# A change to a kernel

A Trainium2 kernel in raw Bass. Each change is traced through the code before it is run; then its result is given, and at the end why.

## The inputs

From the reference program:

~~~python
D_MODEL = 1024
BATCH = 1
SEQ = 1024
DEPTH = 2
DEC_BATCH = 8
DEC_SEQ = 16
PAST_LEN = 512
CHUNK = 64
N_ATTN_LAYERS = (DEPTH + 1) // 2
N_SSM_LAYERS = DEPTH // 2
EPS = 1e-6
F32 = jnp.float32
A_HEADS = 8
A_KV_HEADS = 2
A_GROUP = A_HEADS // A_KV_HEADS
HEAD_DIM = 64
A_WIDTH = A_HEADS * HEAD_DIM
KV_WIDTH = A_KV_HEADS * HEAD_DIM
WINDOW = 128
BAND_CHUNKS = WINDOW // CHUNK
ROPE_DIM = HEAD_DIM // 4
ROPE_THETA = 500000.0
ATTN_SCALE = HEAD_DIM ** -0.5
WIN_CACHE = min(WINDOW, PAST_LEN)
WIN_PROMPT = min(WINDOW, SEQ)
B_WIDTH = D_MODEL // 2
B_CONV = 3
AB_IN = A_WIDTH + 2 * KV_WIDTH + 3 * B_WIDTH
AB_OUT_IN = A_WIDTH + B_WIDTH
SSM_INNER = 2 * D_MODEL
SSM_HEADDIM = 64
SSM_HEADS = SSM_INNER // SSM_HEADDIM
SSM_GROUPS = 4
SSM_HPG = SSM_HEADS // SSM_GROUPS
SSM_STATE = 128
SSM_CONV = 4
SSM_GN = SSM_GROUPS * SSM_STATE
SSM_CONV_CH = SSM_INNER + 2 * SSM_GN
SSM_IN = 2 * SSM_INNER + 2 * SSM_GN + SSM_HEADS
D_FF = -(-8 * D_MODEL // (3 * 256)) * 256
def setup_inputs(seed: int = 0) -> dict:
    key = jax.random.key(seed)
    ks = jax.random.split(key, 26)
    NA, NS = N_ATTN_LAYERS, N_SSM_LAYERS
    def nrm(k, shape, scale):
        return jax.random.normal(k, shape, F32) * scale
    dt0 = jnp.exp(jax.random.uniform(ks[20], (NS, SSM_HEADS), F32, math.log(1e-3), math.log(1e-1)))
    return {
        'x_prompt': nrm(ks[0], (BATCH, SEQ, D_MODEL), 1.0),
        'x_sample': nrm(ks[1], (DEC_BATCH, DEC_SEQ, D_MODEL), 1.0),
        'cache_attn_k': nrm(ks[2], (NA, DEC_BATCH, WIN_CACHE, A_KV_HEADS, HEAD_DIM), 1.0),
        'cache_attn_v': nrm(ks[3], (NA, DEC_BATCH, WIN_CACHE, A_KV_HEADS, HEAD_DIM), 1.0),
        'state_sconv': nrm(ks[4], (NA, DEC_BATCH, B_CONV - 1, B_WIDTH), 1.0),
        'state_ssm_conv': nrm(ks[5], (NS, DEC_BATCH, SSM_CONV - 1, SSM_CONV_CH), 1.0),
        'state_ssm': nrm(ks[6], (NS, DEC_BATCH, SSM_HEADS, SSM_HEADDIM, SSM_STATE), 0.1),
        'norm_g': 1.0 + nrm(ks[7], (DEPTH, 4, D_MODEL), 0.05),
        'ab_w_in': nrm(ks[8], (NA, D_MODEL, AB_IN), D_MODEL ** -0.5),
        'ab_w_out': nrm(ks[9], (NA, AB_OUT_IN, D_MODEL), AB_OUT_IN ** -0.5),
        'attn_sinks': nrm(ks[10], (NA, A_HEADS), 0.5),
        'sconv_w': nrm(ks[11], (NA, B_CONV, B_WIDTH), B_CONV ** -0.5),
        'ssm_w_in': nrm(ks[12], (NS, D_MODEL, SSM_IN), D_MODEL ** -0.5),
        'ssm_conv_w': nrm(ks[13], (NS, SSM_CONV, SSM_CONV_CH), SSM_CONV ** -0.5),
        'ssm_conv_b': nrm(ks[14], (NS, SSM_CONV_CH), 0.02),
        'ssm_dt_bias': dt0 + jnp.log(-jnp.expm1(-dt0)),
        'ssm_a_log': jnp.log(jax.random.uniform(ks[15], (NS, SSM_HEADS), F32, 1.0, 16.0)),
        'ssm_d': 1.0 + nrm(ks[16], (NS, SSM_HEADS), 0.1),
        'ssm_norm_g': 1.0 + nrm(ks[17], (NS, SSM_INNER), 0.05),
        'ssm_w_out': nrm(ks[18], (NS, SSM_INNER, D_MODEL), SSM_INNER ** -0.5),
        'ffn_w_gate': nrm(ks[19], (DEPTH, D_MODEL, D_FF), D_MODEL ** -0.5),
        'ffn_w_up': nrm(ks[21], (DEPTH, D_MODEL, D_FF), D_MODEL ** -0.5),
        'ffn_w_down': nrm(ks[22], (DEPTH, D_FF, D_MODEL), D_FF ** -0.5),
    }
def setup_inputs(seed=0):
    import zlib
    import numpy as np
    out = dict(_drawn_inputs(seed))
    spreads = {}
    factors = {'attn_sinks': 8.0}
    for name, (base, spread) in spreads.items():
        noise = np.random.default_rng([zlib.crc32(name.encode()), seed]).standard_normal(out[name].shape)
        drawn = base * np.exp(spread * noise) if base else spread * noise
        out[name] = __import__('jax').numpy.asarray(drawn.astype(out[name].dtype))
    for name, factor in factors.items():
        out[name] = (out[name] * factor).astype(out[name].dtype)
    return out
~~~

## The kernel

This version passes the check below. Parts that the changes do not touch are left out, as marked.

~~~python
from contextlib import ExitStack
import numpy as np
import concourse.bass as bass
from concourse import mybir
F32, F16 = mybir.dt.float32, mybir.dt.float16
AF = mybir.ActivationFunctionType
ALU = mybir.AluOpType
AX_X = mybir.AxisListType.X
ds = bass.ds
P = 128
D, SEQ, STREAMS, STEP = 1024, 1024, 8, 16
T = SEQ + STREAMS * STEP
TT = T // P
BLOCKS, BW = 3, T // 3
BT = TT // BLOCKS
KD = D // P
HEADS, GROUP, HD, CHUNK = 8, 4, 64, 64
PAST = 512
ROPE = HD // 4
DFF = 2816
FT = DFF // P
DOWN_K = FT // 2
SG, SHPG, SHD, SN = 4, 8, 64, 128
SHEADS = SG * SHPG
GW = SHPG * SHD
UNIT = KD * P
WSCALE = 64.0
# ... lines 28 to 33 left out
class Core:
    def __init__(self, nc, ctx, segments):
        self.nc, self.ctx = nc, ctx
# ... lines 37 to 39 left out
        for w, _ in segments:
# ... lines 41 to 48 left out
        self.x_stored = self.sem("x_stored")
        self.x_stores = 0
        self.kv_stored = self.sem("kv_stored")
        self.stage_sems = []
    def sbuf(self, name, shape, dtype, ctx=None):
        return (ctx or self.ctx).enter_context(self.nc.sbuf_tensor(name, shape, dtype))
    def psum(self, name, shape, ctx):
        return ctx.enter_context(self.nc.psum_tensor(name, shape, F32))
    def sem(self, name):
        self.stage_sems.append(self.nc.alloc_semaphore(name))
        return self.stage_sems[-1]
# ... lines 60 to 66 left out
    def load_weights(self, sp, u, i=0):
# ... lines 68 to 76 left out
    def split_hi(self, act, u, i=0, acc=None, acc_value=None):
# ... lines 78 to 83 left out
        self.nc.scalar.activation(self.w_hi[:, u % 2, 0:cols], self.w_raw[:, u % 2, 0:cols], AF.Copy,
                                  scale=WSCALE).then_inc(self.w_hi_ready, 1)
    def split_lo(self, dve, u, i=0, acc=None, acc_value=None):
# ... lines 87 to 95 left out
    def weights_split(self, pe, u, i=0):
        pe.wait_ge(self.w_hi_ready, u + 1 + 2 * i)
        pe.wait_ge(self.w_lo_ready, u + 1 + 2 * i)
    def multiply(self, out, u, k_tiles, x_hi, x_lo, k0, cols, first, last, tile_ready=None):
        for k in range(k_tiles):
            if tile_ready is not None:
                tile_ready(k)
            wh = self.w_hi[:, u % 2, k * P:(k + 1) * P]
            wl = self.w_lo[:, u % 2, k * P:(k + 1) * P]
            xh, xl = x_hi[:, k0 + k, cols], x_lo[:, k0 + k, cols]
            self.nc.tensor.matmul(out, wh, xh, start=(first and k == 0), stop=False)
            self.nc.tensor.matmul(out, wh, xl, start=False, stop=False)
            mm = self.nc.tensor.matmul(out, wl, xh, start=False, stop=(last and k == k_tiles - 1))
        return mm
def blk(b):
    return slice(b * BW, (b + 1) * BW)
def run(engine, n, body):
    body(0, True, n == 1)
    if n > 3:
        with engine.Fori(1, n - 1) as i:
            body(i, False, False)
    else:
        for i in range(1, n - 1):
            body(i, False, False)
    if n > 1:
        body(n - 1, False, True)
# ... lines 122 to 129 left out
def split_u(c, eng, split, s, u, i, last, acc, per=BLOCKS):
# ... lines 131 to 135 left out
class Rms:
    def __init__(self, c, ctx, tag, banks, blocks):
        self.c, self.banks = c, banks
        self.nth = {b: n + 1 for n, b in enumerate(blocks)}
        self.sum_ready, self.root_ready, self.inv_ready, self.spread_ready = (
            c.sem(f"{tag}_{x}") for x in ("sum_ready", "root_ready", "inv_ready", "spread_ready"))
        self.root = c.sbuf(tag + "_root", [P, len(blocks), BT], F32, ctx)
        self.inv = c.sbuf(tag + "_inv", [P, len(blocks), BT], F32, ctx)
    def sums(self, pe, b):
        for k, t in enumerate(tiles_of(b)):
            mm = pe.matmul(self.banks[b][:, BW + k:BW + k + 1], self.c.acc[:, t * P:(t + 1) * P],
                           self.c.ones[:, 0:1], start=True, stop=True)
        mm.then_inc(self.sum_ready, 1)
    def roots(self, act, b):
        act.wait_ge(self.sum_ready, self.nth[b])
        self.c.nc.scalar.activation(self.root[:, self.nth[b] - 1, :], self.banks[b][:, BW:BW + BT], AF.Sqrt,
                                    bias=self.c.eps[:, 0:1], scale=MODEL_SCALE).then_inc(self.root_ready, 1)
    def inverses(self, dve, b):
        dve.wait_ge(self.root_ready, self.nth[b])
        n = self.nth[b] - 1
        self.c.nc.vector.reciprocal(self.inv[:, n, :], self.root[:, n, :]).then_inc(self.inv_ready, 1)
    def spread(self, pe, b):
        pe.wait_ge(self.inv_ready, self.nth[b])
        for k in range(BT):
            mm = pe.matmul(self.banks[b][:, k * P:(k + 1) * P],
                           self.inv[:, self.nth[b] - 1, k:k + 1].to_broadcast([P, P]), self.c.ident,
                           start=True, stop=True)
        mm.then_inc(self.spread_ready, 1)
def tiles_of(b):
    return range(BT * b, BT * (b + 1))
class Lead:
    def __init__(self, c, ctx, tag, post, pre, x_in, x_out, banks, bufs, pool_lo=5, early=False, tail=False):
        self.c, self.post, self.pre, self.x_in, self.x_out, self.pool_lo = c, post, pre, x_in, x_out, pool_lo
        self.early, self.tail = early, tail
        blocks = list(range(BLOCKS))
        self.res = [] if not post else RES_EARLY if tail else blocks[len(RES_EARLY):] if early else blocks
        self.squares = SQ_EARLY if tail else [] if not pre else blocks[len(SQ_EARLY):] if early else blocks
        self.pool_x = not pre
        self.xr, self.sq, self.h = bufs
        self.slots = self.xr.shape[1] if post else 0
        self.ring = self.sq.shape[1]
        self.x_loaded = [[c.sem(f"{tag}_x_loaded{b}{k}") for k in range(2)] for b in range(BLOCKS)]
# ... lines 178 to 187 left out
    def x_done(self, engine, tiles):
        if self.pool_x:
            engine.wait_ge(self.x_ready, (tiles + 1) // 2)
            if tiles > 1:
                engine.wait_ge(self.x_pool, tiles // 2)
        else:
            engine.wait_ge(self.x_ready, tiles)
    def load_x(self, sp, n):
        b, half = self.res[n], KD // 2
# ... lines 197 to 201 left out
    def store_x(self, sp, n):
        half = KD // 2
# ... lines 204 to 208 left out
    def sync(self, sp, between=None):
        if not self.post:
            half = KD // 2
            for b in range(BLOCKS):
                for k in range(2):
                    rows = slice(k * half, (k + 1) * half)
                    sp.dma_start(self.c.y[:, rows, blk(b)], self.x_in[:, rows, blk(b)]
                                 ).then_inc(self.x_loaded[b][k], 16)
                between(b)
            return
        for n in range(len(self.res)):
            self.load_x(sp, n)
        for n in range(len(self.res)):
            self.store_x(sp, n)
    def sync_end(self, sp):
        if self.post:
            sp.wait_ge(self.c.x_stored, 16 * self.c.x_stores)
    def tensor(self, pe, work=None):
# ... lines 227 to 257 left out
    def sums(self, pe, b):
        if b in self.squares:
            pe.wait_ge(self.sum_done, (KD - 1) * (self.squares.index(b) + 1))
        self.rms_x.sums(pe, b)
    def tile_ready(self, pe, b):
        def wait(k):
            if k < self.pool_lo:
                pe.wait_ge(self.lo_pool, self.pool_lo * b + k + 1)
            else:
                pe.wait_ge(self.lo_dve, (KD - self.pool_lo) * b + k - self.pool_lo + 1)
        return wait
# ... lines 269 to 282 left out
    def residual(self, dve, b, tiles):
# ... lines 284 to 286 left out
        def scale(j):
            y = c.y[:, j, blk(b)]
            v.scalar_tensor_tensor(y, y, c.gain(*self.post, j), self.rms_y.banks[b][:, 0:BW],
                                   ALU.mult, ALU.mult).then_inc(self.scaled, 1)
# ... lines 291 to 303 left out
    def vector(self, dve, between=None):
# ... lines 305 to 314 left out
        def finish(b):
# ... lines 316 to 325 left out
            for j in range(self.pool_lo, KD):
                dve.wait_ge(self.hi_ready, KD * b + j + 1)
# ... lines 328 to 338 left out
    def square(self, act, b, tiles):
# ... lines 340 to 342 left out
        for j in tiles:
            if self.post and b in self.res:
                self.x_done(act, KD * self.res.index(b) + j + 1)
            elif not self.post:
                act.wait_ge(self.x_loaded[b][2 * j // KD], 16)
            n = (KD - 1) * self.squares.index(b) + j - 1
            if j and n >= self.ring:
                act.wait_ge(self.sum_done, n - self.ring + 1)
            out = self.sq[:, n % self.ring] if j else c.acc[:, blk(b)]
            self.c.nc.scalar.activation(out, c.y[:, j, blk(b)], AF.Square).then_inc(self.sq_ready, 1)
    def scalar(self, act, between=None):
        a, c = self.c.nc.scalar, self.c
        def root(b):
            self.rms_x.roots(act, b)
        def finish(b):
            for j in range(KD):
                act.wait_ge(self.h_ready, KD * b + j + 1)
                a.copy(c.x_hi[:, j, blk(b)], self.h[:, j]).then_inc(self.hi_ready, 1)
        if self.early and self.pre:
            root(0)
        for b in self.res:
            self.rms_y.roots(act, b)
        if self.pre:
            self.in_turn(lambda b, tiles: self.square(act, b, tiles), root, finish, between)
    def add_x_pool(self, pool, b):
        n, c = self.res.index(b), self.c
        for j in range(1, KD, 2):
            pool.wait_ge(self.x_loaded[b][2 * j // KD], 16)
            pool.wait_ge(self.scaled, KD * n + j + 1)
            y = c.y[:, j, blk(b)]
            c.nc.gpsimd.tensor_tensor(y, y, self.xr[:, n % self.slots, j], ALU.add).then_inc(self.x_pool, 1)
    def add_squares(self, pool, b, tiles):
        for j in tiles if b in self.squares else ():
            if j:
                i = self.squares.index(b)
                n = (KD - 1) * i + j - 1
                pool.wait_ge(self.sq_ready, KD * i + j + 1)
                if n:
                    pool.wait_ge(self.sum_done, n)
                acc = self.c.acc[:, blk(b)]
                self.c.nc.gpsimd.tensor_tensor(acc, acc, self.sq[:, n % self.ring], ALU.add).then_inc(self.sum_done, 1)
    def gpsimd(self, pool):
        g, c = self.c.nc.gpsimd, self.c
        def finish(b):
            for j in range(self.pool_lo):
                pool.wait_ge(self.hi_ready, KD * b + j + 1)
                g.tensor_tensor(c.x_lo[:, j, blk(b)], self.h[:, j], c.x_hi[:, j, blk(b)], ALU.subtract
                                ).then_inc(self.lo_pool, 1)
        if self.pre:
            self.in_turn(lambda b, tiles: self.add_squares(pool, b, tiles), lambda b: None, finish)
# ... lines 393 to 398 stand in the diff
    return xr, c.sbuf(tag + "_sq", [P, ring, BW], F32, ctx), c.sbuf(tag + "_h", [P, KD, BW], F32, ctx) if h else None
def stage_qkv(c, a, s):
    nc, n, rot = c.nc, 6, 5
    with ExitStack() as ctx:
        tables = c.sbuf("rope_tables", [P, 2, T], F32, ctx)
        raw = c.sbuf("qkv_raw", [P, 3, BW], F32, ctx)
        part = c.sbuf("rope_parts", [P, 2, 2, BW], F32, ctx)
        bank = [c.psum(f"qkv{b}", [P, 512], ctx) for b in range(3)]
        swapped = [c.psum(f"swapped{b}", [P, 512], ctx) for b in range(3)]
        lead = Lead(c, ctx, "n0_lead", None, (0, 0), a["x"], None, swapped,
                    lead_buffers(c, ctx, "n0", 0), pool_lo=2)
        tables_loaded = c.sem("tables_loaded")
        consts_loaded, eps_set = c.sem("consts_loaded"), c.sem("eps_set")
        acc_ready, raw_ready, swap_ready, v_ready = (c.sem(x) for x in
                                                     ("qkv_acc", "qkv_raw_ready", "qkv_swapped", "v_ready"))
        cos_done, sin_done, rope_done = c.sem("rope_cos"), c.sem("rope_sin"), c.sem("rope_done")
        block = ctx.enter_context(nc.Block())
        def q_parts(j, b):
            lo, hi = b * BW // CHUNK, min((b + 1) * BW, SEQ) // CHUNK
            parts = [(c.q_prompt[:, lo:hi, j, :], 0, (hi - lo) * CHUNK)]
            if b == BLOCKS - 1:
                parts.append((c.q_stream[:, :, j, :], (hi - lo) * CHUNK, BW))
            return parts
        @block.sync
        def _(sp):
# ... lines 424 to 430 left out
            lead.sync(sp, constants_and_weights)
# ... lines 432 to 442 left out
        def _(pe):
# ... lines 444 to 449 left out
            def first_unit(b, part, hook):
                if part == 0:
                    c.multiply(bank[b][:, 0:BW], s, KD, c.x_hi, c.x_lo, 0, blk(b), True, True, hook
                               ).then_inc(acc_ready, 1)
# ... lines 454 to 458 left out
            for j in range(1, n):
                c.weights_split(pe, s + j)
                for b in range(BLOCKS):
                    m = 3 * j + b
                    pe.wait_ge(raw_ready, m - 2)
                    c.multiply(bank[b][:, 0:BW], s + j, KD, c.x_hi, c.x_lo, 0, blk(b), True, True
                               ).then_inc(acc_ready, 1)
# ... lines 466 to 468 left out
        def _(act):
# ... lines 470 to 484 left out
        def _(dve):
# ... lines 486 to 511 left out
        def _(pool):
# ... lines 513 to 522 left out
def stage_mixer(c, a, s):
    nc = c.nc
    scale = HD ** -0.5
# ... lines 526 to 528 left out
    with ExitStack() as ctx:
# ... lines 530 to 545 left out
        v_ready, v_copied, o_ready, out_ready, hi_ready, lo_ready = (
# ... lines 547 to 549 left out
        gate = c.sbuf("gate_c", [P, T], F32, ctx)
# ... lines 551 to 553 left out
        bank = [c.psum(f"cv{b}", [P, 512], ctx) for b in range(2)]
        hist_loaded, zeroed, taps_loaded = c.sem("shist_loaded"), c.sem("shist_zeroed"), c.sem("staps_loaded")
        acc_ready, gate_ready, u_ready, tap_done, gated_ready, gated_hi, gated_lo = (
# ... lines 557 to 565 left out
        def shape(step):
# ... lines 567 to 577 left out
        def _(sp):
# ... lines 579 to 597 left out
        def _(pe):
            def front(i):
# ... lines 600 to 606 left out
                for g in range(2):
                    half = slice(64 * g, 64 * g + 64)
# ... lines 609 to 642 left out
            def times_values(i):
# ... lines 644 to 650 left out
                for g in range(2):
                    half = slice(64 * g, 64 * g + 64)
# ... lines 653 to 682 left out
        def _(dve):
# ... lines 684 to 758 left out
            def products_read(ms):
                for m in ms:
                    j, kind, b = products[m]
                    src = bank[m % 2]
                    lo, hi = b * BW, min((b + 1) * BW, SEQ)
# ... lines 764 to 800 left out
        def _(act):
# ... lines 802 to 852 left out
        def _(pool):
# ... lines 854 to 870 left out
def stage_project_y(c, tag, s, per, k_tiles, x_hi, x_lo, post, x_in, x_out):
    nc = c.nc
    steps = KD * per // 2
    tiles = 2 // per
    end = s + KD * per
    with ExitStack() as ctx:
        sq = c.sbuf(tag + "_sq", [P, 3, BW], F32, ctx)
        bank = [c.psum(f"{tag}{b}", [P, 512], ctx) for b in range(3)]
        last_bank = bank if per == 2 else [c.psum(f"{tag}_last{b}", [P, 512], ctx) for b in range(3)]
        early = Lead(c, ctx, tag + "_tail", post, None, x_in, x_out,
                     [c.psum(f"{tag}_tail{b}", [P, 512], ctx) for b in RES_EARLY],
                     lead_buffers(c, ctx, tag + "_tail", 1, 2, False), tail=True)
        acc_ready, y_ready, sq_ready, sum_done = (c.sem(f"{tag}_{x}") for x in ("acc", "y", "sq", "sum"))
        block = ctx.enter_context(nc.Block())
        @block.sync
        def _(sp):
# ... lines 887 to 894 left out
        def _(pe):
# ... lines 896 to 912 left out
            def body(i, first, last):
# ... lines 914 to 928 left out
        def _(act):
# ... lines 930 to 946 left out
            def body(i, first, last):
# ... lines 948 to 950 left out
                for j in range(2):
                    if per == 1 or j == 1:
                        t = j if per == 1 else 0
                        for b in range(BLOCKS):
                            m = 3 * t + b
                            act.wait_ge(acc_ready, 3 * j + b + 1 + 6 * i)
                            nc.scalar.mul(c.y[:, ds(tiles * i + t, 1), blk(b)], bank[b][:, 0:BW].unsqueeze(1),
                                          1 / WSCALE).then_inc(y_ready, 1)
                            if not (first and m < 3):
                                act.wait_ge(sum_done, m - 2 + 3 * tiles * i)
                            nc.scalar.activation(sq[:, b, :], bank[b][:, 0:BW], AF.Square, scale=1 / WSCALE
                                                 ).then_inc(sq_ready, 1)
# ... lines 963 to 965 left out
        def _(dve):
            def last_step(i):
                def add(b):
                    for t in range(tiles):
                        n = 3 * tiles * i + tiles * b + t
                        dve.wait_ge(sq_ready, n + 1)
                        dve.wait_ge(sum_done, n)
                        nc.vector.tensor_tensor(c.acc[:, blk(b)], c.acc[:, blk(b)], sq[:, n % 3, :], ALU.add
                                                ).then_inc(sum_done, 1)
                add(0)
                early.rms_y.inverses(dve, 0)
                dve.wait_ge(y_ready, 3 * tiles * i + tiles)
# ... lines 978 to 985 left out
            def body(i, first, last):
# ... lines 987 to 989 left out
                for j in range(2):
                    if per == 1 or j == 1:
                        t = j if per == 1 else 0
                        for b in range(BLOCKS):
                            m = 3 * t + b
                            dve.wait_ge(sq_ready, m + 1 + 3 * tiles * i)
                            if first and t == 0:
                                nc.vector.tensor_copy(c.acc[:, blk(b)], sq[:, b, :]).then_inc(sum_done, 1)
                            else:
                                dve.wait_ge(sum_done, m - 2 + 3 * tiles * i)
                                nc.vector.tensor_tensor(c.acc[:, blk(b)], c.acc[:, blk(b)], sq[:, b, :], ALU.add
                                                        ).then_inc(sum_done, 1)
                    split_u(c, dve, c.split_lo, s, s + j, i, False, acc_ready)
            run(dve, steps, body)
        @block.gpsimd
        def _(pool):
            early.add_x_pool(pool, 0)
            early.add_squares(pool, 0, range(KD))
            early.add_x_pool(pool, 1)
def stage_final(c, a, x_in):
    with ExitStack() as ctx:
        banks = [c.psum(f"end_spread{b}", [P, 512], ctx) for b in range(BLOCKS)]
        lead = Lead(c, ctx, "end", (1, 3), None, x_in, a["y_out"], banks, lead_buffers(c, ctx, "end", 1), early=True)
        block = ctx.enter_context(c.nc.Block())
        @block.sync
        def _(sp):
            lead.sync(sp)
            lead.sync_end(sp)
        @block.tensor
        def _(pe):
            lead.tensor(pe)
        @block.scalar
        def _(act):
            lead.scalar(act)
        @block.vector
        def _(dve):
            lead.vector(dve)
        @block.gpsimd
        def _(pool):
            lead.gpsimd(pool)
# ... lines 1030 to 1054 stand in the diff
            load_ring(c, sp, s, s + 2 * FT)
# ... lines 1056 to 1114 stand in the diff
        mid_lo = c.sbuf(tag + "_mid_lo", [P, FT, T], F16, ctx)
        stage_gate_up(c, tag + "_gu", s, mid_hi, mid_lo, (layer, 1), (layer, 2), x_in, x_mid, early)
        c.end_stage()
        stage_project_y(c, tag + "_dn", s + 2 * FT, 2, DOWN_K, mid_hi, mid_lo, (layer, 3), x_mid, x_out)
        c.end_stage()
class SSM:
    def __init__(self, c, ctx):
        shape = [P, TT, SHEADS]
        self.dt, self.ea, self.dend = (c.sbuf("ssm_" + n, shape, F32, ctx) for n in ("dt", "ea", "dend"))
        self.chunk_decay = c.sbuf("ssm_chunk_decay", [P, SEQ // P, SHEADS], F32, ctx)
        self.stream_decay = c.sbuf("ssm_stream_decay", [P, STREAMS, SHEADS], F32, ctx)
        self.d = c.sbuf("ssm_d", [P, SHEADS], F32, ctx)
        self.da_hi, self.da_lo = (c.sbuf("ssm_" + n, shape, F16, ctx) for n in ("da_hi", "da_lo"))
        self.tri_strict = c.sbuf("ssm_tri_strict", [P, P], F16, ctx)
class Dt:
    def __init__(self, c, s, m, banks, mem, work):
        self.c, self.s, self.m = c, s, m
        self.rows_loaded, self.acc_ready, self.sums_ready = c.sem("ssm_rows_loaded"), c.sem("dt_acc"), c.sem("dt_sums")
        self.neg_abs, self.exp_done, self.u_ready, self.ln_done, self.da_ready, self.a_ready = (
            c.sem("dt_" + x) for x in ("neg_abs", "exp", "u", "ln", "da", "a"))
        self.da_split, self.step, self.diff_ready, self.decays = (
            c.sem("dt_" + x) for x in ("da_split", "step", "diff", "decays"))
        self.ps_dt, self.ps_cum, self.ps_tot, self.ps_str = banks
        self.work = work[:, 0:6 * TT * SHEADS].rearrange("p (k n) -> p k n", k=6)
        ends = np.cumsum([0, TT * SHEADS, STREAMS * SHEADS, SHEADS, 3 * SHEADS]).tolist()
        dta, by_s, self.neg_a, rows = (mem[:, lo:hi] for lo, hi in zip(ends, ends[1:]))
        self.dta = dta.rearrange("p (t h) -> p t h", t=TT)
        self.by_s = by_s.rearrange("p (t h) -> p t h", t=STREAMS)
        self.rows = rows.rearrange("p (k h) -> p k h", k=3)
    def flat(self, t):
        return t[:, :, :].rearrange("p a b -> p (a b)")
    def w(self, k):
        return self.work[:, k, :]
    def project(self, pe, b, ready):
# ... lines 1149 to 1151 left out
        for t in tiles_of(b):
# ... lines 1153 to 1159 left out
            if t == TT - 1:
                mm.then_inc(self.acc_ready, 1)
    def sums(self, pe):
        c, n, np_ = self.c, TT * SHEADS, SEQ // P * SHEADS
        pe.wait_ge(self.da_ready, 2)
        da = self.flat(self.dta)
        pe.matmul(self.ps_cum[:, 0:np_], c.tri_incl, da[:, 0:np_], start=True, stop=True)
        pe.matmul(self.ps_cum[:, np_:n], c.tri_block, da[:, np_:n], start=True, stop=True)
        pe.matmul(self.ps_tot[:, 0:np_], c.ones, da[:, 0:np_], start=True, stop=True)
        pe.matmul(self.ps_tot[:, np_:n], c.block_ones, da[:, np_:n], start=True, stop=True)
        pe.matmul(self.ps_str[:, 0:STREAMS * SHEADS], c.ones, self.flat(self.by_s), start=True, stop=True
                  ).then_inc(self.sums_ready, 1)
    def vector_start(self, dve):
        v, c, n = self.c.nc.vector, self.c, TT * SHEADS
        dve.wait_ge(self.rows_loaded, 16)
        dve.wait_ge(self.acc_ready, 1)
        bias = self.rows[:, 0, :].unsqueeze(1).to_broadcast([P, TT, SHEADS])
        v.scalar_tensor_tensor(self.w(0).rearrange("p (a b) -> p a b", a=TT),
                               self.ps_dt[:, 0:n].rearrange("p (a b) -> p a b", a=TT), 1 / WSCALE, bias,
                               ALU.mult, ALU.add).then_inc(self.step, 1)
        dve.wait_ge(self.step, 1)
        v.tensor_scalar(self.w(1), self.w(0), -1.0, None, ALU.mult).then_inc(self.step, 1)
# ... lines 1182 to 1185 left out
        v.tensor_scalar(self.w(3), self.w(2), 1.0, None, ALU.add).then_inc(self.u_ready, 1)
# ... lines 1187 to 1236 left out
def stage_ssm(c, a, s, m, x_in, x_out):
# ... lines 1238 to 1240 left out
    with ExitStack() as ctx:
# ... lines 1242 to 1257 left out
        sq = flat[:, 0:3 * BW].rearrange("p (b n) -> p b n", b=3)
        SLOTS = 4
# ... lines 1260 to 1266 left out
        early = g_parts[:, :, :, :].rearrange("p a j t -> p (a j t)").bitcast(F32)
        lead = Lead(c, ctx, "dt_lead", (0, 3), (1, 0), x_in, x_out, conv_bank,
# ... lines 1269 to 1274 left out
        sem = lambda name: c.sem("ss_" + name)
# ... lines 1276 to 1295 left out
        def wait_ge(engine, semaphore, value):
            if not isinstance(value, int) or value > 0:
                engine.wait_ge(semaphore, value)
        def each_group(engine, body, end=None):
# ... lines 1300 to 1322 left out
        ring = [(k + 1) % SLOTS for k in range(STREAMS)]
# ... lines 1324 to 1335 left out
        def _(sp):
# ... lines 1337 to 1386 left out
        def _(pe):
# ... lines 1388 to 1559 left out
            def split(g, j, z=None):
                u = turn_base(g) + j
                wait_ge(act, c.w_loaded[u % 2], 16 * (u // 2 + 1) + 16 * (n_units // 2) * g)
                if z is not None:
                    wait_ge(act, z_ready, TT * g)
                    q = 2 * z
                    out = wz_hi[:, q:q + 2, :].rearrange("p a b -> p (a b)")
                else:
                    out = c.w_hi[:, u % 2, 0:UNIT]
                nc.scalar.activation(out, c.w_raw[:, u % 2, 0:UNIT], AF.Copy, scale=WSCALE
                                     ).then_inc(c.w_hi_ready, 1)
# ... lines 1571 to 1589 left out
            def silu(g, j):
                wait_ge(act, tap_done, 8 * (j + 1) + 8 * n_conv * g)
                nc.scalar.activation(xbc[:, j, :], xbc[:, j, :], AF.Silu, bias=bias[:, ds(n_conv * g + j, 1)]
                                     ).then_inc(xbc_ready, 1)
# ... lines 1594 to 1695 left out
            def split(g, j, z=None):
                u = turn_base(g) + j
                wait_ge(dve, c.w_hi_ready, u + 1 + n_units * g)
                if z is not None:
                    q = 2 * z
                    hi, lo = (w[:, q:q + 2, :].rearrange("p a b -> p (a b)") for w in (wz_hi, wz_lo))
                    wait_ge(dve, z_ready, TT * g)
                else:
                    hi, lo = c.w_hi[:, u % 2, 0:UNIT], c.w_lo[:, u % 2, 0:UNIT]
                v_.scalar_tensor_tensor(lo, c.w_raw[:, u % 2, 0:UNIT], WSCALE, hi, ALU.mult, ALU.subtract
                                        ).then_inc(c.w_lo_ready, 1)
# ... lines 1707 to 1799 left out
            def add_square(n):
                b = n % 3
                dve.wait_ge(ysq_ready, n + 1)
                if n < 3:
                    ins = v_.tensor_copy(c.acc[:, blk(b)], sq[:, b, :])
                else:
                    dve.wait_ge(ysum_done, n - 2)
                    ins = v_.tensor_tensor(c.acc[:, blk(b)], c.acc[:, blk(b)], sq[:, b, :], ALU.add)
                ins.then_inc(ysum_done, 1)
# ... lines 1809 to 1975 left out
        c.x_hi, c.x_lo = c.sbuf("x_hi", [P, KD, T], F16), c.sbuf("x_lo", [P, KD, T], F16)
        c.y = c.sbuf("y", [P, KD, T], F32)
        c.acc = c.sbuf("acc", [P, T], F32)
# ... lines 1979 to 1984 left out
        c.gain = lambda layer, which, j: c.gains[:, (layer * 4 + which) * KD + j:(layer * 4 + which) * KD + j + 1]
# ... lines 1986 to 2026 left out
    half = ROPE // 2
# ... lines 2028 to 2043 left out
    lead = w.shape[:-1]
# ... lines 2045 to 2091 left out
    rows = np.stack([i["ssm_dt_bias"][0], i["ssm_a_log"][0], i["ssm_d"][0]])
# ... lines 2093 to 2111 left out
    sp = r["new_state_prompt"].T.reshape(1, 1, SHEADS, SHD, SN)
# ... lines 2113 to 2127 left out
~~~

## The check

Each version is built for the chip and then run in the instruction-level simulator with its race detector on. The run must end, and the outputs must be finite and agree with the reference within bounds. A version can fail by a data race, a semaphore race, a deadlock, NaN or inf, wrong values, a read of memory that it has not written, or a refusal by the build. The simulator fills memory that was never written with NaN and refuses most reads of bytes that still belong to an earlier tile.

## Change 1, to the kernel above

~~~diff
--- before.py
+++ after.py
@@ -393,6 +393,189 @@
             return
         for b in self.res:
             self.add_x_pool(pool, b)
+class Start:
+    def __init__(self, c, ctx, tag, post, pre, x_in, x_out, y_banks, x_banks, bufs, early, pool_tiles):
+        self.c, self.post, self.pre, self.x_in, self.x_out = c, post, pre, x_in, x_out
+        self.early, self.pool_tiles = early, pool_tiles
+        self.res = [2] if early else list(range(BLOCKS))
+        self.squares = [1, 2] if early else list(range(BLOCKS))
+        self.xr, self.sq = bufs
+        self.slots, self.ring = self.xr.shape[1], self.sq.shape[1]
+        self.x_loaded = [[c.sem(f"{tag}_x_loaded{b}{k}") for k in range(2)] for b in range(BLOCKS)]
+        self.rms_y = Rms(c, ctx, tag + "_post", y_banks, self.res)
+        self.rms_x = Rms(c, ctx, tag + "_pre", x_banks, range(BLOCKS))
+        self.scaled, self.x_ready, self.x_pool = (
+            c.sem(f"{tag}_{x}") for x in ("scaled", "x_ready", "x_pool"))
+        self.sq_ready, self.sum_done, self.hi_ready, self.lo_ready, self.factor_ready = (
+            c.sem(f"{tag}_{x}") for x in ("sq", "sum", "hi", "lo", "factor"))
+    def x_done(self, engine, b, tiles):
+        if b not in self.res:
+            return
+        n = self.res.index(b)
+        on_pool = sum(j in self.pool_tiles for j in range(tiles))
+        if tiles > on_pool:
+            engine.wait_ge(self.x_ready, (KD - len(self.pool_tiles)) * n + tiles - on_pool)
+        if on_pool:
+            engine.wait_ge(self.x_pool, len(self.pool_tiles) * n + on_pool)
+    def sync(self, sp):
+        half = KD // 2
+        for n, b in enumerate(self.res):
+            for k in range(2):
+                if n >= self.slots:
+                    self.x_done(sp, self.res[n - self.slots], half * (k + 1))
+                rows = slice(k * half, (k + 1) * half)
+                sp.dma_start(self.xr[:, n % self.slots, rows], self.x_in[:, rows, blk(b)]).then_inc(self.x_loaded[b][k], 16)
+        for b in self.res:
+            for k in range(2):
+                self.x_done(sp, b, half * (k + 1))
+                rows = slice(k * half, (k + 1) * half)
+                sp.dma_start(self.x_out[:, rows, blk(b)], self.c.y[:, rows, blk(b)]).then_inc(self.c.x_stored, 16)
+                self.c.x_stores += 1
+    def sync_end(self, sp):
+        sp.wait_ge(self.c.x_stored, 16 * self.c.x_stores)
+    def sums(self, pe, b):
+        if b in self.squares:
+            pe.wait_ge(self.sum_done, (KD - 1) * (self.squares.index(b) + 1))
+        if b > 1:
+            pe.wait_ge(self.factor_ready, b - 1)
+        self.rms_x.sums(pe, b)
+    def tile_ready(self, pe, b):
+        def wait(k):
+            pe.wait_ge(self.lo_ready, KD * b + k + 1)
+        return wait
+    def tensor(self, pe, work):
+        if self.early:
+            self.rms_y.sums(pe, 2)
+            self.sums(pe, 0)
+            self.rms_y.spread(pe, 2)
+            self.rms_x.spread(pe, 0)
+        else:
+            for b in self.res:
+                self.rms_y.sums(pe, b)
+            self.rms_y.spread(pe, 0)
+        for b in range(BLOCKS):
+            work(b, 0, self.tile_ready(pe, b))
+            if not self.early and b + 1 < BLOCKS:
+                self.rms_y.spread(pe, b + 1)
+            work(b, 1, None)
+            if b + 1 < BLOCKS:
+                n = b + 1 if self.early else b
+                self.sums(pe, n)
+                if b or not self.early:
+                    self.rms_x.spread(pe, n)
+    def tensor_last(self, pe, part):
+        if part == 0:
+            self.sums(pe, 2)
+        else:
+            self.rms_x.spread(pe, 2)
+    def residual(self, dve, b, j):
+        v, c, n = self.c.nc.vector, self.c, self.res.index(b)
+        if j < KD:
+            y = c.y[:, j, blk(b)]
+            v.scalar_tensor_tensor(y, y, c.gain(*self.post, j), self.rms_y.banks[b][:, 0:BW], ALU.mult, ALU.mult
+                                   ).then_inc(self.scaled, 1)
+        if j and j - 1 not in self.pool_tiles:
+            y = c.y[:, j - 1, blk(b)]
+            dve.wait_ge(self.x_loaded[b][2 * (j - 1) // KD], 16)
+            dve.wait_ge(self.scaled, KD * n + j)
+            v.tensor_tensor(y, y, self.xr[:, n % self.slots, j - 1], ALU.add).then_inc(self.x_ready, 1)
+    def part_lo(self, dve, b, j):
+        c = self.c
+        dve.wait_ge(self.hi_ready, KD * b + j + 1)
+        if b in self.res and j in self.pool_tiles:
+            self.x_done(dve, b, j + 1)
+        c.nc.vector.scalar_tensor_tensor(c.x_lo[:, j, blk(b)], c.y[:, j, blk(b)], c.gain(*self.pre, j),
+                                         c.x_hi[:, j, blk(b)], ALU.mult, ALU.subtract).then_inc(self.lo_ready, 1)
+    def factor(self, dve, b):
+        c = self.c
+        dve.wait_ge(self.rms_x.spread_ready, b + 1)
+        c.nc.vector.tensor_scalar(c.acc[:, blk(b)], self.rms_x.banks[b][:, 0:BW], 1 / WSCALE, None, ALU.mult
+                                  ).then_inc(self.factor_ready, 1)
+    def vector(self, dve):
+        if self.early:
+            for j in range(4):
+                self.part_lo(dve, 0, j)
+            self.rms_y.inverses(dve, 2)
+            self.rms_x.inverses(dve, 0)
+            for j in range(4, KD):
+                self.part_lo(dve, 0, j)
+            self.factor(dve, 0)
+            for j in range(KD):
+                self.part_lo(dve, 1, j)
+            self.block_in(dve, 2)
+            self.rms_x.inverses(dve, 1)
+            self.factor(dve, 1)
+            return
+        for b in self.res:
+            self.rms_y.inverses(dve, b)
+        for b in self.res:
+            self.block_in(dve, b)
+            if b:
+                self.rms_x.inverses(dve, b - 1)
+                self.factor(dve, b - 1)
+    def block_in(self, dve, b):
+        dve.wait_ge(self.rms_y.spread_ready, self.rms_y.nth[b])
+        for j in range(KD + 3):
+            if j <= KD:
+                self.residual(dve, b, j)
+            if j >= 3:
+                self.part_lo(dve, b, j - 3)
+    def vector_last(self, dve):
+        self.rms_x.inverses(dve, 2)
+        self.factor(dve, 2)
+    def part_hi(self, act, b, j):
+        c = self.c
+        self.x_done(act, b, j + 1)
+        c.nc.scalar.activation(c.x_hi[:, j, blk(b)], c.y[:, j, blk(b)], AF.Copy, scale=c.gain(*self.pre, j)
+                               ).then_inc(self.hi_ready, 1)
+    def square(self, act, b, j):
+        c = self.c
+        n = (KD - 1) * self.squares.index(b) + j - 1
+        if j and n >= self.ring:
+            act.wait_ge(self.sum_done, n - self.ring + 1)
+        out = self.sq[:, n % self.ring] if j else c.acc[:, blk(b)]
+        c.nc.scalar.activation(out, c.y[:, j, blk(b)], AF.Square).then_inc(self.sq_ready, 1)
+    def scalar(self, act):
+        if self.early:
+            for j in range(4):
+                self.part_hi(act, 0, j)
+            self.rms_y.roots(act, 2)
+            self.rms_x.roots(act, 0)
+            for j in range(4, KD):
+                self.part_hi(act, 0, j)
+        else:
+            for b in self.res:
+                self.rms_y.roots(act, b)
+        for b in self.squares:
+            for j in range(KD):
+                self.part_hi(act, b, j)
+                if b == 2 and j == 4:
+                    self.rms_x.roots(act, 1)
+                if not self.early and b == 1 and j == 4:
+                    self.rms_x.roots(act, 0)
+                self.square(act, b, j)
+    def scalar_last(self, act):
+        self.rms_x.roots(act, 2)
+    def add_square(self, pool, b, j):
+        i = self.squares.index(b)
+        n = (KD - 1) * i + j - 1
+        pool.wait_ge(self.sq_ready, KD * i + j + 1)
+        if n:
+            pool.wait_ge(self.sum_done, n)
+        acc = self.c.acc[:, blk(b)]
+        self.c.nc.gpsimd.tensor_tensor(acc, acc, self.sq[:, n % self.ring], ALU.add).then_inc(self.sum_done, 1)
+    def gpsimd(self, pool):
+        c = self.c
+        for b in self.squares:
+            for j in range(KD):
+                if b in self.res and j in self.pool_tiles:
+                    n = self.res.index(b)
+                    y = c.y[:, j, blk(b)]
+                    pool.wait_ge(self.x_loaded[b][2 * j // KD], 16)
+                    pool.wait_ge(self.scaled, KD * n + j + 1)
+                    c.nc.gpsimd.tensor_tensor(y, y, self.xr[:, n % self.slots, j], ALU.add).then_inc(self.x_pool, 1)
+                if j:
+                    self.add_square(pool, b, j)
 RES_EARLY, SQ_EARLY = [0, 1], [0]
 def lead_buffers(c, ctx, tag, slots=2, ring=4, h=True):
     xr = c.sbuf(tag + "_xr", [P, slots, KD, BW], F32, ctx) if slots else None
@@ -1030,25 +1213,31 @@
 def stage_gate_up(c, tag, s, mid_hi, mid_lo, post, pre, x_in, x_out, early):
     nc = c.nc
     with ExitStack() as ctx:
-        sil = c.sbuf(tag + "_silu", [P, 3, BW], F32, ctx)
+        gate = c.sbuf(tag + "_gate", [P, 3, BW], F32, ctx)
         mid = c.sbuf(tag + "_mid", [P, 3, BW], F32, ctx)
-        bank = [c.psum(f"{tag}{b}", [P, 512], ctx) for b in range(6)]
+        bank = [c.psum(f"{tag}{b}", [P, 512], ctx) for b in range(8)]
         late_hi, late_lo = (x[:, FT - 18:FT, :].rearrange("p j t -> p (j t)").bitcast(F32) for x in (mid_hi, mid_lo))
         xr = late_hi[:, 0:2 * KD * BW].rearrange("p (a j t) -> p a j t", a=2, j=KD)
         sq = late_lo[:, 0:4 * BW].rearrange("p (k t) -> p k t", k=4)
-        h = late_lo[:, 4 * BW:(4 + KD) * BW].rearrange("p (j t) -> p j t", j=KD)
-        lead = Lead(c, ctx, tag + "_lead", post, pre, x_in, x_out, bank[3:6], (xr, sq, h), 4 if early else 5,
-                    early)
-        acc_ready, sil_ready, mid_ready, hi_ready, lo_ready = (
-            c.sem(f"{tag}_{x}") for x in ("acc", "sil", "mid", "hi", "lo"))
+        lead = Start(c, ctx, tag + "_lead", post, pre, x_in, x_out, bank[3:6], [bank[6], bank[7], bank[6]], (xr, sq), early,
+                     (1, 3, 5) if early else (3, 6))
+        acc_ready, scaled, sil_ready, gate_ready, mid_ready, hi_ready, lo_ready = (
+            c.sem(f"{tag}_{x}") for x in ("acc", "scaled", "sil", "gate", "mid", "hi", "lo"))
         block = ctx.enter_context(nc.Block())
-        def acc_at(first, j, b):
-            return 2 * b + j + 1 if first else 3 * j + b + 1
-        def split_next(eng, split, j, i, first, last):
-            if first:
-                split(eng, s + j + 2, 0, acc_ready, 5 + j)
+        LEADING = 2
+        def acc_at(i, leading, j, b):
+            return (2 * b + j if leading else 3 * j + b) + 1 + 6 * i
+        def split_next(eng, split, j, i, leading, last):
+            if leading:
+                split(eng, s + 2 * i + j + 2, 0, acc_ready, 6 * i + 5 + j)
             else:
                 split_u(c, eng, split, s, s + j, i, last, acc_ready)
+        def each_step(engine, body):
+            for i in range(LEADING):
+                body(i, True, False)
+            with engine.Fori(LEADING, FT - 1) as i:
+                body(i, False, False)
+            body(FT - 1, False, True)
         @block.sync
         def _(sp):
             lead.sync(sp)
@@ -1056,59 +1245,87 @@
             lead.sync_end(sp)
         @block.tensor
         def _(pe):
+            def product(i, j, b, hook=None):
+                if not (isinstance(i, int) and i == 0):
+                    pe.wait_ge((scaled, mid_ready)[j], b - 2 + 3 * i)
+                c.multiply(bank[3 * j + b][:, 0:BW], s + j, KD, c.x_hi, c.x_lo, 0, blk(b), True, True, hook
+                           ).then_inc(acc_ready, 1)
             def first_step(b, j, hook):
                 c.weights_split(pe, s + j)
-                c.multiply(bank[3 * j + b][:, 0:BW], s + j, KD, c.x_hi, c.x_lo, 0, blk(b), True, True, hook
-                           ).then_inc(acc_ready, 1)
-            def body(i, first, last):
-                if first:
+                product(0, j, b, hook)
+            def body(i, leading, last):
+                if leading and i == 0:
                     lead.tensor(pe, first_step)
-                    return
-                for j, used in enumerate((sil_ready, mid_ready)):
-                    c.weights_split(pe, s + j, i)
+                elif leading:
                     for b in range(BLOCKS):
-                        pe.wait_ge(used, b - 2 + 3 * i)
-                        c.multiply(bank[3 * j + b][:, 0:BW], s + j, KD, c.x_hi, c.x_lo, 0, blk(b), True, True
-                                   ).then_inc(acc_ready, 1)
-            run(pe, FT, body)
+                        for j in range(2):
+                            c.weights_split(pe, s + j, i)
+                            product(i, j, b)
+                            if b == 0 and j == 1:
+                                lead.tensor_last(pe, 0)
+                            if b == 1 and j == 0:
+                                lead.tensor_last(pe, 1)
+                else:
+                    for j in range(2):
+                        c.weights_split(pe, s + j, i)
+                        for b in range(BLOCKS):
+                            product(i, j, b)
+            each_step(pe, body)
         @block.scalar
         def _(act):
             lead.scalar(act)
-            def body(i, first, last):
+            def body(i, leading, last):
                 for b in range(BLOCKS):
-                    act.wait_ge(acc_ready, acc_at(first, 0, b) + 6 * i)
-                    if not first:
-                        act.wait_ge(mid_ready, b - 2 + 3 * i)
-                    nc.scalar.activation(sil[:, b, :], bank[b][:, 0:BW], AF.Silu, scale=1 / WSCALE
-                                         ).then_inc(sil_ready, 1)
-                split_next(act, c.split_hi, 0, i, first, last)
+                    if leading and i == 0 and b == 2:
+                        lead.scalar_last(act)
+                    act.wait_ge(scaled, b + 1 + 3 * i)
+                    nc.scalar.activation(gate[:, b, :], gate[:, b, :], AF.Silu).then_inc(sil_ready, 1)
+                split_next(act, c.split_hi, 0, i, leading, last)
                 for b in range(BLOCKS):
                     act.wait_ge(mid_ready, b + 1 + 3 * i)
                     nc.scalar.copy(mid_hi[:, ds(i, 1), blk(b)], mid[:, b, :].unsqueeze(1)).then_inc(hi_ready, 1)
-                split_next(act, c.split_hi, 1, i, first, last)
-            run(act, FT, body)
+                split_next(act, c.split_hi, 1, i, leading, last)
+            each_step(act, body)
         @block.vector
         def _(dve):
             lead.vector(dve)
-            def body(i, first, last):
-                split_next(dve, c.split_lo, 0, i, first, last)
+            def scale(i, leading, b):
+                dve.wait_ge(acc_ready, acc_at(i, leading, 0, b))
+                if leading:
+                    dve.wait_ge(lead.factor_ready, b + 1)
+                if not (isinstance(i, int) and i == 0):
+                    dve.wait_ge(mid_ready, b - 2 + 3 * i)
+                nc.vector.tensor_tensor(gate[:, b, :], bank[b][:, 0:BW], c.acc[:, blk(b)], ALU.mult).then_inc(scaled, 1)
+            def combine(i, leading, b):
+                dve.wait_ge(acc_ready, acc_at(i, leading, 1, b))
+                dve.wait_ge(gate_ready, b + 1 + 3 * i)
+                if not (isinstance(i, int) and i == 0):
+                    dve.wait_ge(lo_ready, b - 2 + 3 * i)
+                nc.vector.tensor_tensor(mid[:, b, :], bank[3 + b][:, 0:BW], gate[:, b, :], ALU.mult).then_inc(mid_ready, 1)
+            def body(i, leading, last):
                 for b in range(BLOCKS):
-                    dve.wait_ge(acc_ready, acc_at(first, 1, b) + 6 * i)
-                    dve.wait_ge(sil_ready, b + 1 + 3 * i)
-                    if not first:
-                        dve.wait_ge(lo_ready, b - 2 + 3 * i)
-                    nc.vector.scalar_tensor_tensor(mid[:, b, :], bank[3 + b][:, 0:BW], 1 / WSCALE, sil[:, b, :],
-                                                   ALU.mult, ALU.mult).then_inc(mid_ready, 1)
-                split_next(dve, c.split_lo, 1, i, first, last)
-            run(dve, FT, body)
+                    if leading and i == 0 and b == 2:
+                        lead.vector_last(dve)
+                    scale(i, leading, b)
+                split_next(dve, c.split_lo, 0, i, leading, last)
+                for b in range(BLOCKS):
+                    combine(i, leading, b)
+                split_next(dve, c.split_lo, 1, i, leading, last)
+            each_step(dve, body)
         @block.gpsimd
         def _(pool):
             lead.gpsimd(pool)
-            with pool.Fori(0, FT) as i:
+            def body(i):
+                for b in range(BLOCKS):
+                    pool.wait_ge(sil_ready, b + 1 + 3 * i)
+                    nc.gpsimd.tensor_tensor(gate[:, b, :], gate[:, b, :], c.acc[:, blk(b)], ALU.mult
+                                            ).then_inc(gate_ready, 1)
                 for b in range(BLOCKS):
                     pool.wait_ge(hi_ready, b + 1 + 3 * i)
                     nc.gpsimd.tensor_tensor(mid_lo[:, ds(i, 1), blk(b)], mid[:, b, :].unsqueeze(1),
                                             mid_hi[:, ds(i, 1), blk(b)], ALU.subtract).then_inc(lo_ready, 1)
+            with pool.Fori(0, FT) as i:
+                body(i)
 def feed_forward(c, tag, s, layer, x_in, x_mid, x_out, early):
     with ExitStack() as ctx:
         mid_hi = c.sbuf(tag + "_mid_hi", [P, FT, T], F16, ctx)
~~~

### Trace

1. Hunks in order.
- Hunk 1 adds class `Start`. It has `rms_y` on `y_banks`, `rms_x` on `x_banks`, and semaphores `scaled`, `x_ready`, `x_pool`, `sq`, `sum`, `hi`, `lo`, `factor`. It writes `c.x_hi`, `c.x_lo` and `c.y`, and it overwrites `c.acc` with the scaled spread factor.
- Hunk 2, set-up: `sil` becomes `gate` with the same shape, `bank` grows from 6 to 8, and `h` is dropped. `rms_y` uses banks 3 to 5 and `rms_x` uses banks 6, 7, 6. New semaphores are `scaled` and `gate_ready`, and two leading steps replace the single first step.
- Hunk 3 rewrites the PE, ACT, DVE and Pool bodies. PE runs `tensor_last` inside step 1, ACT and DVE run `scalar_last` and `vector_last` inside step 0 before block 2, and Pool multiplies `gate` by `c.acc`.

2. Shapes and space. T = 1152, BW = 384 and BT = 3, so `sums` writes columns 384 to 386 of a 512-column bank and `spread` writes columns 0 to 383. Eight banks of 512 fp32 are exactly the eight PSUM banks of 2 KiB per partition given by the Trainium skill's PSUM page. SBUF does not grow in the printed lines.

3. Operands. Pool's new `tensor_tensor` touches only `gate` and `c.acc`, both in SBUF. DVE's `scale` and `combine` take one PSUM input each. `part_hi` passes a `[P, 1]` gain as scale. All are legal.

4. Are `c.acc` reads of the post-norm finished before `square` overwrites it? With `early` false, ACT runs `self.rms_y.roots(act, b)` for all three blocks first, waiting `sum_ready` 1, 2, 3. With `early` true, only block 2 needs the post-norm and `rms_y.roots(act, 2)` precedes its square. `factor` waits for `spread_ready`, which PE reaches only after that block's `sums`. This closes.

5. Does `bank[3]` get product (0, j=1) while DVE still reads the post-norm spread there? `work(0, 0, ...)` waits `lo_ready` up to 8. `part_lo(b, 7)` waits `hi_ready` 8, which follows `x_done`, which follows `scaled`. All eight reads of that bank are behind it. Banks 4 and 5 follow the same way for blocks 1 and 2. Bank 6 is reused for block 2 behind `pe.wait_ge(self.factor_ready, b - 1)`, that is 1, after `factor(0)` has read it. No bank conflict is found.

6. Counts of `x_ready` and `x_pool`. With `pool_tiles` (3, 6), eight tiles give `x_ready` 6 and `x_pool` 2 per block, matching `KD - len(self.pool_tiles)`. `block_in` runs j = 0 to 10, with the residual to j = 8, so tile 7 is added at j = 8 and `part_lo(7)` comes at j = 10. Its `part_lo(0)` at j = 3 needs only `x_ready` 1, which was posted at j = 1. This closes.

7. PE order in `tensor`, `early` false.
- b=0: `work(0,0)`, `rms_y.spread(1)`, `work(0,1)`, then n = 0: `sums(0)`, `rms_x.spread(0)`.
- b=1: `work(1,0)`, `rms_y.spread(2)`, `work(1,1)`, `sums(1)`, `rms_x.spread(1)`.
- b=2: `work(2,0)`, `work(2,1)` and nothing more.
`rms_x.sum_ready` stands at 2 and `acc_ready` is 6 above its start. ACT's `rms_x.roots(act, 1)`, met at b == 2, j == 4, needs `sum_ready` 2. That needs block 1's `lo_ready` and squares, all earlier on their queues. `tensor` therefore finishes.

8. Who then issues `sums(2)`? Only `tensor_last(pe, 0)`, inside PE's step 1:
`c.weights_split(pe, s + j, i)`, `product(i, j, b)`, `if b == 0 and j == 1: lead.tensor_last(pe, 0)`.
The first instruction of step 1 is `weights_split(pe, s, 1)`, which waits `w_hi_ready` ≥ s + 1 + 2 = s + 3 and `w_lo_ready` ≥ s + 3. These counts mean that unit s + 2 has been split.

9. Can unit s + 2 be split by then? In step 0, ACT's loop over b comes first. At b = 2 it runs `lead.scalar_last(act)`, so `rms_x.roots(act, 2)` waits `sum_ready` ≥ nth[2] = 3. Only after that loop comes `split_next(act, c.split_hi, 0, ...)`, which splits s + 2. DVE likewise runs `vector_last`, whose `inverses(2)` waits `root_ready` 3, before `split_next(dve, c.split_lo, 0, ...)`. Could an earlier split supply s + 2? The split writes `c.w_hi[:, u % 2]`, the slot of unit s, and it is gated by `acc_ready` at 5, the last j=0 product of step 0. No printed line splits it sooner.

10. The cycle with `early` false: PE waits for `w_hi_ready` s + 3; ACT is held by `sum_ready` 3 before it issues that split; `sum_ready` 3 comes from `sums(2)`, which is behind PE's wait. Even without the weights, `product(1, 1, 0)` waits `mid_ready` 1, and `combine(0, ..., 0)` is behind `vector_last` on DVE. That is a second cycle through the same `sums(2)`.

11. Does `early` true escape? There `n = b + 1`. After `sums(0)` and `rms_x.spread(0)`, b=0 gives `sums(1)` without a spread. At b=1, n = 2, so PE issues `sums(2)` and `rms_x.spread(pe, 2)`. This supplies `sum_ready` 3, but `spread(1)` is never issued. `spread(2)` waits `inv_ready` 3.

12. DVE with `early` true ends `vector` with `inverses(dve, 1)` and `self.factor(dve, 1)`. The factor waits `spread_ready` ≥ 2, where only `spread(0)` has counted. The third inverse is in `vector_last`, behind that wait. PE waits for `inv_ready` 3 and DVE waits for `spread_ready` 2: a cycle again. The prerequisites `sum_done` 14 and `factor_ready` 1 are met by Pool and by `factor(0)`, so PE does reach this wait.

13. The calls to `feed_forward` are left out, so which value each layer passes is not visible. Both values lead to a cycle, so this does not matter.

14. Remaining places. `acc_at` for leading steps counts 2b + j + 1 + 6i, the order in which PE issues. `gate` is reused behind `mid_ready` b + 1 in step 1, after `combine` has read it. `mid` is reused behind `lo_ready`, and Pool's gate multiply waits `sil_ready`. In step 0, `scale(b)` waits for `factor_ready` b + 1. `split_u` after the leading steps is left out but is not reached.

15. Weighing. No earlier race, unwritten read or illegal operand was found in the printed lines. The stop is certain on every schedule, since each engine follows its own program order and no other increment can meet the waits. With `early` false it lies between PE's step 1 weight wait and `sum_ready` 3. With `early` true it comes sooner, at `inv_ready` 3 against `spread_ready` 2. The forecast is a hang in the first gate-and-up stage that runs.

Verdict before the run: it deadlocks (chance of passing: 3 in 100).

### Result

The version deadlocked.

~~~text
DeadlockException: Deadlock detected!
simulate(): machine quiescent with 25 timeline(s) still parked — deadlock:
  core 0 I-5078: parked on SemWait { wait: SyncWait { sync_type: semaphore, id: 102, ant_name: Some("w_hi_ready"), wait_mode: sem_ge_reg, wait_value: None, wait_reg: Some("SP_tmp_5075") }, receive_overhead_ns: 0 }
  core 0 I-5258: parked on SemWait { wait: SyncWait { sync_type: semaphore, id: 118, ant_name: Some("f0_gu_lead_pre_inv_ready"), wait_mode: sem_ge_imm, wait_value: Some(3), wait_reg: None }, receive_overhead_ns: 29 }
  core 0 I-5893: parked on SemWait { wait: SyncWait { sync_type: semaphore, id: 129, ant_name: Some("f0_gu_scaled"), wait_mode: sem_ge_imm, wait_value: Some(1), wait_reg: None }, receive_overhead_ns: 8 }
[cut]
~~~

## Trying a fix

Step 12 found it: `f0_gu_lead_pre_inv_ready` at 3 is PE's `spread(2)`, and `f0_gu_scaled` at 1 is ACT's, behind DVE's `factor(1)`. The `n = b + 1` lines set it off. Step 10's cycle needs mending too: each block's sums and spread must end its step 0 products.

~~~diff
--- before.py
+++ after.py
@@ -459,14 +459,7 @@
                 self.rms_y.spread(pe, b + 1)
             work(b, 1, None)
-            if b + 1 < BLOCKS:
-                n = b + 1 if self.early else b
-                self.sums(pe, n)
-                if b or not self.early:
-                    self.rms_x.spread(pe, n)
-    def tensor_last(self, pe, part):
-        if part == 0:
-            self.sums(pe, 2)
-        else:
-            self.rms_x.spread(pe, 2)
+            if b or not self.early:
+                self.sums(pe, b)
+                self.rms_x.spread(pe, b)
     def residual(self, dve, b, j):
         v, c, n = self.c.nc.vector, self.c, self.res.index(b)
@@ -1262,8 +1255,4 @@
                             c.weights_split(pe, s + j, i)
                             product(i, j, b)
-                            if b == 0 and j == 1:
-                                lead.tensor_last(pe, 0)
-                            if b == 1 and j == 0:
-                                lead.tensor_last(pe, 1)
                 else:
                     for j in range(2):
~~~

With either `early`, PE now issues sums and spreads for blocks 0, 1, 2 in order. `spread(1)` releases `factor(1)`; `sums(2)` follows `work(2, 1)` and releases `roots(2)`, then `vector_last`. None of these needs unit s + 2. Bank 6 stays guarded by `factor_ready` 1. What remains is a race or a wrong value in the loop or a left-out split that the hang hid; the printed counts agree, so passing is likely. Chance of passing: 82 in 100.

The patched version passed the check.

The pass confirms that `early` true, the value in the stage that stopped, no longer hangs. The patched version was not run on a chip. The patch cures the fault but gives up PE's deferral of block 2's sums and spread into step 1. "Must end its step 0 products" is too strong: with `early` true, block 0's sums and spread still precede `work(0, 0, ...)`.

## Why change 1 failed

The deciding rule comes from the code: each engine runs its waits in program order, so waits that form a cycle can never be met. The Trainium skill's page on debugging hangs names unsatisfiable waits as a cause, so a chip would hang too. Before the change, the printed bodies called nothing of the lead between their steps: `lead.vector(dve)` and `lead.scalar(act)` stood ahead of them, and PE's step 1 had no lead work for them to wait on.

The trace in hindsight. The forecast was right, and steps 11 and 12 decided it. The result settles step 13's doubt for the stage that stopped: it ran with `early` true, since the other order would hold PE at its step 1 weight wait with `scaled` already at 2. The cycle of steps 8 to 10 lies in the `early` false order and was not seen in a run. The patched version has neither cycle. Step 13 rested on left-out call lines, harmlessly, because both orders had been traced.

To carry over. When a software pipeline delays a block's sum and spread past other work, list for each value of the mode flag which call issues every block's spread. Then check that no engine needs that count before the work which lets the issuing engine reach it.
